# A change to a kernel

A Trainium2 kernel in raw Bass. Each change is traced through the code before it is run; then its result is given, and at the end why.

## The inputs

From the reference program:

~~~python
D_MODEL = 1024
BATCH = 1
SEQ = 256
DEPTH = 2
EPS = 1e-6
PLE_DIM = 256
N_BRANCHES = 4
CONV_CH = 512
CONV_K = 31
SSM_HEADS = 8
SSM_HEAD_DIM = 64
SSM_INNER = SSM_HEADS * SSM_HEAD_DIM
SSM_GROUPS = 2
SSM_STATE = 64
SSM_CONV = 5
SSM_CONV_CH = SSM_INNER + 2 * SSM_GROUPS * SSM_STATE
SSM_CHUNK = 128
ATT_PATTERNS = ((128, 1), (512, 4), (2048, 16))
ATT_GROUPS = len(ATT_PATTERNS)
ATT_HEADS = 8
ATT_HEAD_DIM = 64
ATT_WIDTH = ATT_HEADS * ATT_HEAD_DIM
REL_BUCKETS = 32
REL_MAX_DIST = 1024
FNET_GROUPS = 4
FNET_GROUP_DIM = 128
FNET_WIDTH = FNET_GROUPS * FNET_GROUP_DIM
FFN_DIM = 2816
N_EXPERTS = 8
TOP_K = 2
EXPERT_DIM = 3584
ATT_IN_COLS = 3 * ATT_GROUPS * ATT_WIDTH
CONV_IN_COLS = 2 * CONV_CH
SSM_IN_COLS = SSM_INNER + SSM_CONV_CH + 2 * SSM_HEADS
FNET_IN_COLS = FNET_WIDTH
OFF_CONV = ATT_IN_COLS
OFF_SSM = OFF_CONV + CONV_IN_COLS
OFF_FNET = OFF_SSM + SSM_IN_COLS
IN_COLS = OFF_FNET + FNET_IN_COLS
kernel_name = 'hybrid_parallel_mixer_encoder'
~~~

The reference program's inputs, by name, type and shape:

~~~text
x: float32 [1, 256, 1024]
p: float32 [2, 1, 256, 256]
rel_bias: float32 [32, 24]
norm_mix: float32 [2, 1024]
w_in: float32 [2, 1024, 7440]
conv_dw: float32 [2, 31, 512]
conv_dw_b: float32 [2, 512]
conv_ln_g: float32 [2, 512]
conv_ln_b: float32 [2, 512]
conv_out: float32 [2, 512, 1024]
ssm_conv_w: float32 [2, 5, 768]
ssm_conv_b: float32 [2, 768]
ssm_a_log: float32 [2, 2, 8]
ssm_dt_bias: float32 [2, 2, 8]
ssm_d: float32 [2, 8]
ssm_norm: float32 [2, 512]
ssm_out: float32 [2, 512, 1024]
attn_out: float32 [2, 512, 1024]
fnet_out: float32 [2, 512, 1024]
w_gate: float32 [2, 4, 1024, 1024]
b_gate: float32 [2, 4, 1024]
w_out: float32 [2, 1024, 1024]
norm_ffn: float32 [2, 1024]
ffn_w1: float32 [1, 1024, 2816]
ffn_w3: float32 [1, 1024, 2816]
ffn_w2: float32 [1, 2816, 1024]
moe_router: float32 [1, 1024, 8]
moe_w1: float32 [1, 8, 1024, 3584]
moe_w3: float32 [1, 8, 1024, 3584]
moe_w2: float32 [1, 8, 3584, 1024]
ple_gate: float32 [2, 1024, 1024]
ple_proj: float32 [2, 256, 1024]
final_norm: float32 [1024]
~~~

## The kernel

This version passes the check below. Parts that the changes do not touch are left out, as marked.

~~~python
from contextlib import ExitStack
import math
import numpy as np
import concourse.bass as bass
from concourse import mybir
F32 = mybir.dt.float32
F32R = mybir.dt.float32r
I32 = mybir.dt.int32
U32 = mybir.dt.uint32
ACT = mybir.ActivationFunctionType
ALU = mybir.AluOpType
AX_X = mybir.AxisListType.X
P = 128
D_MODEL = 1024
SEQ = 256
# ... lines 16 to 29 left out
FFN_DIM, N_EXPERTS, EXPERT_DIM = 2816, 8, 3584
# ... lines 31 to 35 left out
KT = D_MODEL // P
# ... lines 37 to 43 left out
BLK = 2048
RING = 6
COLS = BLK // KT
PROJ_BLOCKS = 29
BRANCH_BLOCKS = 6
MIX_BLOCKS = PROJ_BLOCKS + N_BRANCHES * BRANCH_BLOCKS + 4
MIX_ROUNDS = 10
DENSE_CHUNKS = FFN_DIM // COLS
EXP_CHUNKS = EXPERT_DIM // COLS
DENSE_ROUNDS = (3 * DENSE_CHUNKS + RING - 1) // RING
PASS_ROUNDS = 3 * EXP_CHUNKS // RING
PLE_BLOCKS = 5
LAYER0_ROUNDS = MIX_ROUNDS + DENSE_ROUNDS + 1
UNIT = BLK // 2
# ... lines 58 to 64 stand in the diff
_PARAMS = (("norm_mix", KT), ("norm_ffn", KT), ("final_norm", KT), ("b_gate", N_BRANCHES * KT),
           ("conv_dw", CONV_K * CT), ("conv_b", CT), ("ln_g", CT), ("ln_b", CT),
           ("ssm_w", SSM_CONV * XT), ("ssm_b", XT), ("ssm_norm", CT),
           ("ssm_d", SSM_HEADS), ("a_log", DT), ("dt_bias", DT),
           ("w_dt", KT * DT), ("router", KT * N_EXPERTS),
           ("p", PLE_DIM // P * SEQ))
AT = {}
PK = 0
for _name, _n in _PARAMS:
    AT[_name] = PK
    PK += _n
_CONSTS = (("ident", P), ("upto", P), ("from", P), ("before", P), ("ones", P), ("slots", P),
           ("dft_ch", 2 * P), ("dft_cos", TT * SEQ), ("dft_sin", TT * SEQ), ("experts", N_EXPERTS))
CAT = {}
# ... lines 79 to 95 left out
def trunk_program(nc, x, wm, wd, we, wp, pk_in, cst_in, onehot, relb, out):
    ctx = ExitStack()
    with ctx:
# ... lines 99 to 115 left out
        passes_sb = sb("passes", [P, 1], I32)
# ... lines 117 to 141 left out
        def view(buf, lo, shape, pattern, **sizes):
            n = int(np.prod(shape))
# ... lines 144 to 170 left out
        sca = sb("sca", [P, SEQ])
        lg = sb("lg", [P, TT, N_EXPERTS])
# ... lines 173 to 175 left out
        oh = sb("oh", [P, TT, 2, N_EXPERTS])
        comb = sb("comb", [P, TT, MAX_PASSES + 1])
        msk = sb("msk", [P, TT, N_EXPERTS])
        pos = sb("pos", [P, TT, MAX_PASSES + 1])
# ... lines 180 to 184 left out
        ps = ctx.enter_context(nc.psum_tensor("ps", [P, 8 * 512], F32))
        def bank(b, lo=0, n=512):
            return ps[:, 512 * b + lo:512 * b + lo + n]
# ... lines 188 to 271 left out
        s_rr = sem("passes_ready")
# ... lines 273 to 279 left out
        s_st = sem("scatter_transposed")
        s_stc = sem("scatter_copied")
        s_eo = sem("expert_out_tile")
        s_ea = sem("expert_out_added")
# ... lines 284 to 290 left out
        def load_block(eng, j, src, used=None):
            if used is not None:
                eng.wait_ge(*used)
            eng.dma_start(ring[:, j % RING, :], src).then_inc(s_loaded[j % RING], 16)
        def skip_block(eng, j, used):
            if used is not None:
# ... lines 297 to 313 left out
        def _(sp):
# ... lines 315 to 321 left out
            with sp.Fori(0, DEPTH) as l:
# ... lines 323 to 333 left out
                with sp.If(l < 1):
                    for j in range(RING):
                        load_block(sp, j, wd[j], first_used(j))
                    with sp.Fori(1, DENSE_CHUNKS // 2) as i:
# ... lines 338 to 344 left out
                with sp.Else():
                    for j in range(RING):
                        load_block(sp, j, we[j], first_used(j))
                    def load_round(i, n):
                        for j in range(FIRST_BLOCKS, FIRST_BLOCKS + RING):
                            load_block(sp, j, we[i * RING + j], split_used(i * RING + (n * RING + DENSE_BLOCKS + j)))
                    for j in range(RING, RING + FIRST_BLOCKS):
                        load_block(sp, j, we[j], split_used(DENSE_BLOCKS + j))
                    with sp.Fori(1, N_EXPERTS * PASS_ROUNDS) as i:
                        load_round(i, 0)
                    def finish(n):
                        at = DENSE_BLOCKS + n * PASS_ROUNDS * RING
                        for j in range(FIRST_BLOCKS, RING):
                            skip_block(sp, j, split_used(at + j))
                        load_ple(1, lambda j: split_used(at + RING + j) if j < FIRST_BLOCKS else None)
                    sp.wait_ge(s_rr, 1)
                    n = sp.value_load(passes_sb[0:1, 0:1], min_val=N_EXPERTS, max_val=MAX_PASSES)
                    with sp.If(n > N_EXPERTS):
                        with sp.Fori(0, N_EXPERTS * PASS_ROUNDS) as i:
                            load_round(i, N_EXPERTS * PASS_ROUNDS)
                        finish(MAX_PASSES)
                    with sp.Else():
                        finish(N_EXPERTS)
# ... lines 368 to 371 left out
        def _(pe):
# ... lines 373 to 476 left out
            def ssm_heads(l):
                with pe.Fori(0, 2) as i:
# ... lines 479 to 481 left out
                    for step in range(2):
                        n = l * SSM_HEADS + i * 4 + 2 * step
# ... lines 484 to 488 left out
                        for t in range(4):
                            query_key(l, i, 4 * step + t)
                        for g in range(SSM_GROUPS):
                            pe.wait_ge(s_mm, n + (g + 1))
                            for tt, parts in enumerate((((0, 0), (3, 0), (4, 1)), ((1, 0), (2, 1), (5, 1)))):
                                m = chain(bank(2 + g, tt * 64, 64), [mm_[:, g, b, :] for b, _ in parts],
                                          [xs[:, s, bass.ds(i * P + (step * 64 + g * 256), 64)] for _, s in parts])
# ... lines 496 to 562 left out
            def attention(l):
                with pe.Fori(0, HB) as i:
# ... lines 565 to 575 left out
            def branches(l):
                with pe.Fori(HB, N_BRANCHES) as b:
# ... lines 578 to 597 left out
            def dense():
                def up(c, slot, units):
                    if c is not None:
                        pe.wait_ge(s_hm, c)
                    for u in range(4):
                        pe.wait_ge(s_wl, units + (u + 1))
                        for k in (2 * u, 2 * u + 1):
                            if slot == 0 and c is None and k % 2 == 0:
# ... lines 606 to 612 left out
                def down(c, slot, units, par_, first=False, last=False):
# ... lines 614 to 622 left out
                up(None, 0, 0)
                up(1, 4, 4)
                down(0, 2, 8, 0, first=True)
                with pe.Fori(0, (DENSE_CHUNKS - 3) // 2) as i:
                    for c in range(2):
                        up(i * 2 + (c + 2), 4, i * 12 + (10 + 6 * c))
                        down(i * 2 + (c + 1), 2, i * 12 + (14 + 6 * c), (c + 1) % 2)
                c = DENSE_CHUNKS - 2
                up(c + 1, 4, 6 * c + 4)
                down(c, 2, 6 * c + 8, c % 2)
                down(c + 1, 4, 6 * c + 10, (c + 1) % 2, last=True)
            def route():
                pe.wait_ge(s_xn, 4 * KT)
                for tt in range(TT):
                    m = chain(bank(4, tt * N_EXPERTS, N_EXPERTS), [xn[:, k, tt * P:tt * P + P] for k in range(KT)],
                              [par("router", k * N_EXPERTS, N_EXPERTS) for k in range(KT)])
# ... lines 639 to 645 left out
                chain(bank(5, 0, N_EXPERTS), [con("before")], [msk[:, 0, :]])
                chain(bank(5, N_EXPERTS, N_EXPERTS), [con("ones"), con("before")], [msk[:, 0, :], msk[:, 1, :]])
                chain(bank(5, 2 * N_EXPERTS, N_EXPERTS), [con("ones")] * 2,
                      [msk[:, 0, :], msk[:, 1, :]]).then_inc(s_rp, 1)
                pe.wait_ge(s_xqc, 4)
            def experts(passes):
                pe.wait_ge(s_rr, 1)
                n_p = pe.value_load(passes_sb[0:1, 0:1], min_val=N_EXPERTS, max_val=MAX_PASSES)
                pe.reg_mov(passes, n_p)
# ... lines 655 to 662 left out
                def up_unit(cc, u, slot, units):
                    pe.wait_ge(s_wl, units + (u + 1))
                    for k in (2 * u, 2 * u + 1):
                        col = (k % 2) * 512
                        m = three(bank(cc % 2), both(xhi, xlo, slice(None), k, slice(0, P)),
# ... lines 668 to 670 left out
                def scatter(n, m_):
                    pe.wait_ge(s_ea, n * KT + (m_ + 1))
                    pe.matmul(bank(6 + m_ % 2, 0, SEQ), yx[:, m_ * P:m_ * P + P], sca[:, :],
                              start=True, stop=True).then_inc(s_eo, 1)
                gather(0)
                pe.wait_ge(s_stc, 1)
                for q in range(4):
                    pe.matmul(bank(4 + q // 2, (q % 2) * SEQ, SEQ), con("ident"), sca[:, :], start=True, stop=True)
                for u in range(4):
                    if u % 2 == 0:
                        pe.wait_ge(s_xl, 4 + u // 2 + 1)
                    up_unit(0, u, 0, DENSE_UNITS)
                with pe.Fori(0, n_p) as q:
                    c0 = q * EXP_CHUNKS + DENSE_CHUNKS
                    u0 = q * PASS_UNITS + (DENSE_UNITS + FIRST_UNITS)
                    def step(k, cc, between=None):
                        units = u0 + k * 6
                        pe.wait_ge(s_hm, c0 + k)
                        for u in range(4):
# ... lines 690 to 696 stand in the diff
                                for half in range(2):
                                    m = pe.transpose(bank(2 + cc % 2, half * P, P), gt[:, 0, half * P:half * P + P],
                                                     con("ident"))
                                m.then_inc(s_ht, 1)
                        if cc == EXP_CHUNKS - 2:
                            pe.wait_ge(s_stc, q + 2)
                            gather(q + 1)
                        if cc == 0:
                            pe.wait_ge(s_edc, q + 1)
                        pe.wait_ge(s_hl, c0 + k + 1)
                        for half in range(2):
                            pe.wait_ge(s_wl, units + (5 + half))
                            for col in range(0, D_MODEL, 512):
                                m = three(bank(4 + col // 512), both(hhi, hlo, slice(None), cc % 2, half, slice(0, P)),
                                          both(whi, wlo, slice(None), 2 + half, slice(col, col + 512)),
                                          cc == 0 and half == 0, cc == EXP_CHUNKS - 1 and half == 1)
                            m.then_inc(s_wu, 1)
                    step(0, 0)
                    pe.wait_ge(s_stc, q + 1)
# ... lines 716 to 722 stand in the diff
                        m = pe.transpose(bank(6, tt * P, P), gatw[:, tt, :], con("ident"))
                    m.then_inc(s_st, 1)
                    with pe.Fori(1, EXP_CHUNKS // 2 - 1) as i:
                        for c in range(2):
                            step(i * 2 + c, 2 + c)
                    step(EXP_CHUNKS - 2, EXP_CHUNKS - 2)
                    step(EXP_CHUNKS - 1, EXP_CHUNKS - 1)
                done = pe.snap(passes, min_val=N_EXPERTS, max_val=MAX_PASSES)
                pe.wait_ge(s_edc, done + 1)
                pe.wait_ge(s_stc, done + 1)
                for m_ in range(KT):
                    scatter(done, m_)
            def ple(l, passes):
                pe.wait_ge(s_h, l * 3 + 3)
                r = l * (LAYER0_ROUNDS - DENSE_ROUNDS) + pe.snap(passes, min_val=0, max_val=MAX_PASSES) * PASS_ROUNDS \
                    + l + (MIX_ROUNDS + DENSE_ROUNDS)
                wait_block(pe, r, 4)
                for m_ in range(KT):
                    if m_ % 2 == 0:
                        wait_block(pe, r, m_ // 2)
                    if m_ >= 2:
                        pe.wait_ge(s_pt, l * KT + (m_ - 1))
# ... lines 745 to 761 left out
            with pe.Fori(0, DEPTH) as l:
# ... lines 763 to 775 left out
                with pe.If(l < 1):
# ... lines 777 to 783 left out
        def _(act):
# ... lines 785 to 791 left out
            def project(l):
                base = l * N_PROJ
                def tile(t, dst, func=ACT.Copy, rows=(0, SEQ)):
# ... lines 795 to 819 left out
            def fnet(l):
                for g in range(FNET_GROUPS):
# ... lines 822 to 824 left out
                    act.activation(fa[:, g % 2, :, :], bank(4 + g % 2).rearrange("p (t c) -> p t c", t=TT),
                                   ACT.Copy).then_inc(s_f1c, 1)
# ... lines 827 to 829 left out
            def fnet_tokens(l, g):
                act.wait_ge(s_f2, l * FNET_GROUPS + (g + 1))
                act.activation(ybr[:, FNET * CT + g, :], bank(6 if g % 2 == 0 else 3, 0, SEQ),
                               ACT.Copy).then_inc(s_f2c, 1)
# ... lines 834 to 844 left out
            def ssm_heads(l):
                for tt in range(TT):
                    act.wait_ge(s_xt, l * TT + (tt + 1))
                    act.activation(xs[:, tt, :], bank(4 + tt), ACT.Copy).then_inc(s_xtc, 1)
                with act.Fori(0, 2) as i:
                    def query_key(t):
                        act.wait_ge(s_pj, l * N_PROJ + i * 12 + (T_Q + t + 1))
                        act.activation(qk[:, bass.ds(i * ATT_GROUPS + t // HP, 1), t % HP, :], bank(4 + t % 4, 0, SEQ),
                                       ACT.Copy).then_inc(s_pf, 1)
                    for step in range(2):
                        n = l * SSM_HEADS + i * 4 + 2 * step
                        for g in range(SSM_GROUPS):
                            query_key(4 * step + g)
                            act.wait_ge(s_hc, (n + g) * SSM_HC + SSM_HC)
                            act.activation(ex[:, g, :, :], ex[:, g, :, :], ACT.Exp).then_inc(s_ex, 1)
                        query_key(4 * step + 2)
                        query_key(4 * step + 3)
# ... lines 862 to 866 left out
                for c in range(CT):
                    m = act.activation(ybr[:, SSM * CT + c, :], bank(4 + c // 2, (c % 2) * SEQ, SEQ), ACT.Copy,
# ... lines 869 to 876 left out
            def pair(l, i, half):
# ... lines 878 to 882 left out
                def copy_t(u):
                    act.wait_ge(s_t, n + (u + 1))
                    act.activation(pt[:, u % 2, :], bank(2 * (u % 2), 0, GK), ACT.Copy).then_inc(s_tc, 1)
# ... lines 886 to 899 left out
            def attention(l):
                with act.Fori(0, HB) as i:
# ... lines 902 to 904 left out
                for j in range(2):
                    m = act.activation(ybr[:, ATT * CT + 2 * j:ATT * CT + 2 * j + 2, ::-1],
                                       bank(4 + j).rearrange("p (c t) -> p c t", c=2), ACT.Copy)
                m.then_inc(s_yba, 1)
            def branches(l):
                with act.Fori(HB, N_BRANCHES) as b:
                    for m_ in range(KT):
                        gate(l, b, m_)
            def high(units, first, u, r, j):
# ... lines 914 to 917 left out
                act.activation(whi[:, slot, :], ring[:, j % RING, lo:lo + UNIT], ACT.Copy).then_inc(s_wh, 1)
            def highs(units, first, n, r, j):
                for u in range(n):
                    high(units, first, u, r, j + (first % 2 + u) // 2)
            def dense():
                for k in range(4):
                    act.wait_ge(s_xn, 2 * KT)
                    act.activation(xhi[:, 2 * k:2 * k + 2, :], xn[:, 2 * k:2 * k + 2, :], ACT.Copy).then_inc(s_xh, 1)
                highs(0, 0, 8, MIX_ROUNDS, 0)
                def chunk(c, par_, n, units, r, j, first=False):
                    act.wait_ge(s_wu, (4 if first else c * 6 + 2) + SLOTS)
                    if not first:
                        act.wait_ge(s_hm, c)
                    act.activation(hs[:, :, :], ps[:, 0:1024].rearrange("p (b t) -> p b t", b=2)[:, :, 0:SEQ],
                                   ACT.Silu).then_inc(s_si, 1)
                    if n:
                        highs(units, 2, 1, r, j)
                    act.wait_ge(s_hm, c + 1)
                    act.activation(hhi[:, par_, :, :], hid[:, :, :], ACT.Copy).then_inc(s_hh, 1)
                    for u in range(1, n):
                        high(units, 2, u, r, j + u // 2)
                chunk(0, 0, 6, 8, MIX_ROUNDS, 4, first=True)
                with act.Fori(0, (DENSE_CHUNKS - 3) // 2) as i:
                    for c in range(2):
                        chunk(i * 2 + (c + 1), (c + 1) % 2, 6, i * 12 + (14 + 6 * c), i + MIX_ROUNDS, 7 + 3 * c)
                c = DENSE_CHUNKS - 2
                chunk(c, c % 2, 4, 8 + 6 * c, MIX_ROUNDS, 4 + 3 * c)
                chunk(c + 1, (c + 1) % 2, 0, 0, 0, 0)
            def route():
                act.wait_ge(s_rc, RC_EXP)
                act.activation(rt[:, :, 1:2], rt[:, :, 0:1], ACT.Exp).then_inc(s_re, 1)
                for j in range(4):
                    act.wait_ge(s_xq, j + 1)
                    tt, half = j // 2, j % 2
                    act.activation(mix[:, tt * 4 + half * 2:tt * 4 + half * 2 + 2, :],
                                   bank(2 * tt + half).rearrange("p (c t) -> p c t", c=2), ACT.Copy).then_inc(s_xqc, 1)
            def experts():
                act.wait_ge(s_rr, 1)
                n_p = act.value_load(passes_sb[0:1, 0:1], min_val=N_EXPERTS, max_val=MAX_PASSES)
                def tokens(n):
                    for j in range(2):
                        act.wait_ge(s_xg, n * 2 + (j + 1))
                        act.activation(xhi[:, 4 * j:4 * j + 4, 0:P], bank(6 + j).rearrange("p (c t) -> p c t", c=4),
                                       ACT.Copy).then_inc(s_xgc, 1)
                def sums(n):
                    act.wait_ge(s_wu, n * PASS_UNITS + (DENSE_UNITS + FIRST_UNITS + SLOTS))
                    act.activation(yx[:, :], ps[:, 4 * 512:6 * 512], ACT.Copy).then_inc(s_edc, 1)
# ... lines 965 to 987 stand in the diff
                    act.activation(sca[:, :], bank(6, 0, SEQ), ACT.Copy).then_inc(s_stc, 1)
                    with act.Fori(1, EXP_CHUNKS // 2 - 1) as i:
                        for c in range(2):
                            chunk(i * 2 + c, 2 + c, 4 + 3 * c, r + i)
# ... lines 992 to 998 stand in the diff
                    act.wait_ge(s_pl, l * KT + (KT + m_ + 1))
                    if m_ >= 2:
                        act.wait_ge(s_pt, l * KT + (m_ - 1))
                    act.activation(gs[:, m_ % 2, :], bank(2 * (m_ % 2) + 1, 0, SEQ), ACT.Sigmoid).then_inc(s_pg, 1)
            act.dma_start(relb_sb, relb).then_inc(s_relL, 16)
            act.dma_start(onehot_sb, onehot).then_inc(s_relL, 16)
            act.wait_ge(s_relT, 1)
            act.activation(rows_sb, ps[0:ATT_HEADS, 0:3 * 512].rearrange("p (g c) -> p g c", g=3),
                           ACT.Copy).then_inc(s_relC, 1)
            act.wait_ge(s_relC, 1)
            act.dma_start(scratch.ap(), rows_sb).then_inc(s_relW, 16)
            with act.Fori(0, DEPTH) as l:
                act.wait_ge(s_h, l * 3 + 1)
# ... lines 1012 to 1021 left out
                with act.If(l < 1):
# ... lines 1023 to 1029 left out
        def _(dve):
            def norm(k, gain):
                dve.wait_ge(s_ms, k + 1)
                dve.tensor_scalar(rms_t[:, 0, :], bank(7, 0, SEQ), 1.0 / D_MODEL, EPS, ALU.mult,
                                  ALU.add).then_inc(s_var, 1)
# ... lines 1035 to 1040 left out
            def depthwise(dst, src, taps, w, b, tiles, s, n):
                for tap in range(taps):
                    for c in range(tiles):
                        col = par(w, tap * tiles + c)
                        if tap == 0:
                            i = dve.tensor_scalar(dst[:, c, :], src[:, c, 0:SEQ], col, par(b, c), ALU.mult, ALU.add)
                        else:
                            dve.wait_ge(s, n + ((tap - 1) * tiles + c + 1))
                            i = dve.scalar_tensor_tensor(out=dst[:, c, :], in0=src[:, c, tap:tap + SEQ], scalar=col,
                                                         in1=dst[:, c, :], op0=ALU.mult, op1=ALU.add)
                        i.then_inc(s, 1)
            def ssm_conv(l):
                n = l * (XT * SSM_CONV)
                for c in range(XT):
                    dve.wait_ge(s_pf, l * N_PROJ + (T_XBC + c + 1))
                    for tap in range(SSM_CONV):
                        col = par("ssm_w", tap * XT + c)
                        if tap == 0:
                            i = dve.tensor_scalar(xbc[:, c, :], xbcp[:, c, 0:SEQ], col, par("ssm_b", c), ALU.mult, ALU.add)
                        else:
                            dve.wait_ge(s_xc, n + (c * SSM_CONV + tap))
                            i = dve.scalar_tensor_tensor(out=xbc[:, c, :], in0=xbcp[:, c, tap:tap + SEQ], scalar=col,
                                                         in1=xbc[:, c, :], op0=ALU.mult, op1=ALU.add)
                        i.then_inc(s_xc, 1)
            def time_steps(l):
# ... lines 1066 to 1074 left out
                for tt in range(TT):
                    i = dve.tensor_tensor(raw[:, tt, :], raw[:, tt, :], bias_t, ALU.add)
# ... lines 1077 to 1084 left out
                link(dve.tensor_scalar(dts[:, 4, :], dts[:, 3, :], 2.0, None, ALU.add))
# ... lines 1086 to 1089 left out
                for c in range(15, 1, -2):
                    link(dve.scalar_tensor_tensor(out=dts[:, 1, :], in0=dts[:, 1, :], scalar=1.0 / c,
                                                  in1=dts[:, 7, :], op0=ALU.add, op1=ALU.mult))
                link(dve.scalar_tensor_tensor(out=dts[:, 1, :], in0=dts[:, 1, :], scalar=1.0, in1=dts[:, 6, :],
                                              op0=ALU.add, op1=ALU.mult))
                link(dve.tensor_scalar(dts[:, 2, :], dts[:, 0, :], 0.0, None, ALU.max))
                dt_flat = dt_[:, :, :].rearrange("p t d -> p (t d)")
                link(dve.scalar_tensor_tensor(out=dt_flat, in0=dts[:, 1, :], scalar=2.0, in1=dts[:, 2, :],
                                              op0=ALU.mult, op1=ALU.add))
# ... lines 1099 to 1108 left out
            def conv_norm(l):
                dve.wait_ge(s_lns, l * 2 + 1)
                for c in range(CT):
                    i = dve.scalar_tensor_tensor(out=cvx[:, c, :], in0=bank(7, 0, SEQ), scalar=-1.0 / CONV_CH,
                                                 in1=cv[:, c, :], op0=ALU.mult, op1=ALU.add)
# ... lines 1114 to 1117 left out
                dve.tensor_scalar(rms_t[:, 0, :], bank(7, SEQ, SEQ), 1.0 / CONV_CH, EPS, ALU.mult,
                                  ALU.add).then_inc(s_lnc, 1)
# ... lines 1120 to 1135 left out
            def ssm_heads(l):
                with dve.Fori(0, SSM_HEADS // SSM_GROUPS) as hh:
# ... lines 1138 to 1140 left out
                    for g in range(SSM_GROUPS):
                        c0 = (n + g) * SSM_HC
                        dve.wait_ge(s_r, n + (g + 3))
                        for part in range(4):
                            dve.tensor_tensor_reduce(dg[:, part, :], bank(g, part * P, P), con("ident"), -1.0, 0.0, ALU.mult,
                                                     ALU.add, nb[:, g, part:part + 1]).then_inc(s_hc, 1)
                        dve.wait_ge(s_hc, c0 + 4)
                        dve.tensor_tensor(nb[:, g, 4:5], bank(g, P - 1, 1), nb[:, g, 0:1], ALU.add).then_inc(s_hc, 1)
                        dve.tensor_tensor(nb[:, g, 5:6], bank(g, 3 * P, 1), nb[:, g, 3:4], ALU.add).then_inc(s_hc, 1)
                        dve.wait_ge(s_hc, c0 + 6)
                        for b, (row, col) in enumerate(((0, 0), (1, 4), (1, 1), (2, 2), (2, 5), (3, 3))):
                            i = dve.tensor_scalar(ex[:, g, b, :], bank(g, row * P, P), nb[:, g, col:col + 1], 0.0,
                                                  ALU.add, ALU.min)
# ... lines 1154 to 1167 left out
            def head_y(l, hh, n, g):
                dve.wait_ge(s_y, n + (g + 1))
                for tt in range(TT):
                    i = dve.scalar_tensor_tensor(out=ys[:, tt, bass.ds(hh * 64 + g * 256, 64)],
                                                 in0=xs[:, tt, bass.ds(hh * 64 + g * 256, 64)],
                                                 scalar=pk[:, bass.ds(hh + (AT["ssm_d"] + g * 4), 1)],
                                                 in1=bank(2 + g, tt * 64, 64), op0=ALU.mult, op1=ALU.add)
                i.then_inc(s_yh, 1)
            def ssm_out(l):
# ... lines 1177 to 1180 left out
                for tt in range(TT):
                    if tt:
                        dve.wait_ge(s_yc, c0 + 1 + tt)
                    dve.tensor_tensor_reduce(ysq[:, :], ys[:, tt, :], ys[:, tt, :], 1.0, 0.0, ALU.mult, ALU.add,
                                             yst[:, tt:tt + 1]).then_inc(s_yc, 1)
                dve.wait_ge(s_yc, c0 + 3)
                dve.tensor_scalar(yst[:, 2:4], yst[:, 0:2], 1.0 / SSM_INNER, EPS, ALU.mult, ALU.add).then_inc(s_yc, 1)
# ... lines 1188 to 1193 left out
            def gated(l, b, m_):
# ... lines 1195 to 1198 left out
                dve.tensor_tensor(mix[:, m_, :], mix[:, m_, :], gt[:, m_ % 2, :], ALU.add).then_inc(s_bm, 1)
            def pair(l, i, half):
                n = l * UNITS + i * 8 + 4 * half
                def biased(u):
# ... lines 1203 to 1207 left out
                    dve.scalar_tensor_tensor(out=sa[:, u % 2, :], in0=bank(4, 0, GK),
                                             scalar=float(ATT_HEAD_DIM) ** -0.5, in1=bias[u // TT][:, u % TT, :],
                                             op0=ALU.mult, op1=ALU.add).then_inc(s_sb, 1)
# ... lines 1211 to 1241 left out
            def attention(l):
                dve.memset(mix[:, :, :], 0.0).then_inc(s_mz, 1)
                with dve.Fori(0, HB) as i:
# ... lines 1245 to 1247 left out
            def branches(l):
                with dve.Fori(HB, N_BRANCHES) as b:
# ... lines 1250 to 1252 left out
            def mix_out(l):
                for m_ in range(KT):
                    dve.wait_ge(s_wo, l * KT + (m_ + 1))
                    i = dve.tensor_tensor(h[:, m_, :], h[:, m_, :], bank(m_, 0, SEQ), ALU.add)
# ... lines 1257 to 1264 left out
            def lows(units, first, n, j):
                for u in range(n):
                    low(units, first, u, 0, j + (first % 2 + u) // 2)
            def dense():
# ... lines 1269 to 1272 left out
                lows(0, 0, 8, 0)
                def chunk(c, par_, n, units, j, first=False):
                    dve.wait_ge(s_si, c + 1)
                    if not first:
                        dve.wait_ge(s_hl, c)
                    dve.tensor_tensor(hid[:, :, :], hs[:, :, :],
                                      ps[:, 1024:2048].rearrange("p (b t) -> p b t", b=2)[:, :, 0:SEQ],
                                      ALU.mult).then_inc(s_hm, 1)
                    if n:
                        lows(units, 2, 1, j)
                    dve.wait_ge(s_hh, c + 1)
                    dve.tensor_tensor(hlo[:, par_, :, :], hid[:, :, :], hhi[:, par_, :, :],
                                      ALU.subtract).then_inc(s_hl, 1)
                    for u in range(1, n):
                        low(units, 2, u, 0, j + u // 2)
                chunk(0, 0, 6, 8, 4, first=True)
                with dve.Fori(0, (DENSE_CHUNKS - 3) // 2) as i:
                    for c in range(2):
                        chunk(i * 2 + (c + 1), (c + 1) % 2, 6, i * 12 + (14 + 6 * c), 7 + 3 * c)
                c = DENSE_CHUNKS - 2
                chunk(c, c % 2, 4, 8 + 6 * c, 4 + 3 * c)
                chunk(c + 1, (c + 1) % 2, 0, 0, 0)
                dve.wait_ge(s_wu, DENSE_UNITS + SLOTS)
                for m_ in range(KT):
                    i = dve.tensor_tensor(h[:, m_, :], h[:, m_, :], bank(4 + m_ // 2, (m_ % 2) * SEQ, SEQ), ALU.add)
                i.then_inc(s_h, 1)
            def route():
# ... lines 1300 to 1306 left out
                link(dve.tensor_copy(lg[:, :, :], bank(4, 0, TT * N_EXPERTS).rearrange("p (t e) -> p t e", t=TT)))
# ... lines 1308 to 1313 left out
                for tt in range(TT):
                    for c in range(2):
                        link(dve.tensor_scalar(oh[:, tt, c, :], con("experts", 0, N_EXPERTS), topf[:, tt, c:c + 1], None,
                                               ALU.is_equal))
                    link(dve.tensor_tensor(msk[:, tt, :], oh[:, tt, 0, :], oh[:, tt, 1, :], ALU.add))
                assert done == RC_MASK, done
                dve.wait_ge(s_re, 1)
                link(dve.tensor_scalar(rt[:, :, 2:3], rt[:, :, 1:2], 1.0, None, ALU.add))
                link(dve.reciprocal(rt[:, :, 3:4], rt[:, :, 2:3]))
                link(dve.tensor_tensor(rt[:, :, 4:5], rt[:, :, 3:4], rt[:, :, 1:2], ALU.mult))
                for tt in range(TT):
                    link(dve.tensor_scalar(comb[:, tt, 0:N_EXPERTS], oh[:, tt, 0, :], rt[:, tt, 3:4], None, ALU.mult))
                    link(dve.scalar_tensor_tensor(out=comb[:, tt, 0:N_EXPERTS], in0=oh[:, tt, 1, :], scalar=rt[:, tt, 4:5],
                                                  in1=comb[:, tt, 0:N_EXPERTS], op0=ALU.mult, op1=ALU.add))
                by_pass = comb[:, :, 0:MAX_PASSES].rearrange("p t (r e) -> p t r e", r=2)
                link(dve.tensor_copy(by_pass[:, :, 1, :], by_pass[:, :, 0, :]))
                link(dve.memset(comb[:, :, MAX_PASSES:], 0.0))
                link(dve.memset(pos[:, :, :], -1.0))
                dve.memset(sca[:, :], 0.0).then_inc(s_stc, 1)
                dve.wait_ge(s_rp, 1)
                first = pos[:, :, 0:N_EXPERTS]
                link(dve.tensor_scalar(first, bank(5, 0, TT * N_EXPERTS).rearrange("p (t e) -> p t e", t=TT),
                                       1.0, None, ALU.add))
                link(dve.tensor_tensor(first, first, msk[:, :, :], ALU.mult))
                link(dve.tensor_scalar(first, first, -1.0, None, ALU.add))
                link(dve.tensor_scalar(pos[:, :, N_EXPERTS:MAX_PASSES], first, -float(P), None, ALU.add))
                link(dve.tensor_reduce(cnt[:, 0:1], bank(5, 2 * N_EXPERTS, N_EXPERTS), AX_X, ALU.max))
                link(dve.tensor_scalar(cnt[:, 1:2], cnt[:, 0:1], float(P), float(N_EXPERTS), ALU.is_gt, ALU.mult))
                link(dve.tensor_scalar(cnt[:, 1:2], cnt[:, 1:2], float(N_EXPERTS), None, ALU.add))
                dve.tensor_copy(passes_sb[:, :], cnt[:, 1:2]).then_inc(s_rr, 1)
                dve.wait_ge(s_rr, 1)
            def experts():
                n_p = dve.value_load(passes_sb[0:1, 0:1], min_val=N_EXPERTS, max_val=MAX_PASSES)
                def one_hots(n):
                    for tt in range(TT):
                        i = dve.tensor_scalar(gat[:, tt, :], con("slots"), pos[:, tt, bass.ds(n, 1)], None, ALU.is_equal)
                    i.then_inc(s_g, 1)
                    dve.wait_ge(s_g, n + 1)
                    for tt in range(TT):
                        i = dve.tensor_scalar(gatw[:, tt, :], gat[:, tt, :], comb[:, tt, bass.ds(n, 1)], None, ALU.mult)
                    i.then_inc(s_gw, 1)
                def tokens(n):
                    for j in range(2):
# ... lines 1357 to 1393 stand in the diff
                        for c in range(2):
                            chunk(i * 2 + c, 2 + c, 4 + 3 * c)
# ... lines 1396 to 1404 stand in the diff
                for m_ in range(KT):
                    dve.wait_ge(s_pg, l * KT + (m_ + 1))
                    dve.tensor_tensor(mix[:, m_, :], gs[:, m_ % 2, :], bank(2 * (m_ % 2), 0, SEQ),
                                      ALU.mult).then_inc(s_pt, 1)
                dve.wait_ge(s_pt, l * KT + KT)
                dve.tensor_tensor(h[:, :, :], h[:, :, :], mix[:, :, :], ALU.add).then_inc(s_h, 1)
                dve.wait_ge(s_h, l * 3 + 4)
            dve.sem_inc(s_bm, 2)
            dve.sem_inc(s_ea, 2)
            dve.wait_ge(s_x, 16)
            dve.memset(cnt[:, 2:3], 0.0).then_inc(s_h, 1)
            dve.wait_ge(s_zero, 2)
            dve.wait_ge(s_cst, 16)
            with dve.Fori(0, DEPTH) as l:
# ... lines 1419 to 1431 left out
                with dve.If(l < 1):
# ... lines 1433 to 1437 left out
            norm(2 * DEPTH, "final_norm")
        @block.gpsimd
        def _(pool):
            for t in (glu, xbcp):
                pad = PAD if t is glu else SPAD
                pool.memset(t[:, :, 0:pad], 0.0)
                pool.memset(t[:, :, SEQ + pad:SEQ + 2 * pad], 0.0).then_inc(s_zero, 1)
            pool.wait_ge(s_zero, 2)
            pool.wait_ge(s_relW, 16)
            pool.wait_ge(s_cst, 16)
            def load_bias(l, i, slot):
                for tt in range(TT):
                    src = bass.AP(tensor=scratch.ap().tensor,
                                  offset=(i * 2 + slot) * (ATT_GROUPS * 2 * SEQ) + tt * P,
# ... lines 1452 to 1457 stand in the diff
                    pool.tensor_tensor(glu[:, 2 * pair:2 * pair + 2, PAD:PAD + SEQ], glu_a[:, pair, :, :],
                                       glu_s[:, pair, :, :], ALU.mult).then_inc(s_glu, 1)
                load_bias(l, 0, 0)
                with pool.Fori(0, SSM_HEADS // SSM_GROUPS) as hh:
                    pool.wait_ge(s_dtc, l * DTC + DTC)
                    n = l * SSM_HEADS + hh * 2
                    for g in range(SSM_GROUPS):
                        pool.wait_ge(s_r, n + (g + 1))
                        for d in range(2):
                            for tt in range(TT):
                                col = dta[:, tt, bass.ds(hh + (d * SSM_HEADS + g * 4), 1)]
                                k = pool.tensor_tensor(ua[:, g, 2 * d + tt, :], con("upto" if d == 0 else "from"),
                                                       col.to_broadcast([P, P]), ALU.mult)
                        k.then_inc(s_ua, 1)
                pool.wait_ge(s_f2, l * FNET_GROUPS + FNET_GROUPS)
                pool.sem_inc(s_step, 1)
                load_bias(l, 0, 1)
                with pool.Fori(0, HP) as i:
                    pool.wait_ge(s_pf, l * N_PROJ + N_PROJ)
                    n = l * UNITS + i * 4
                    pool.wait_ge(s_s, n + 1)
                    pool.wait_ge(s_yc, l * SSM_YC + 1)
                    for which in range(2):
                        src = qk[:, which * ATT_GROUPS:(which + 1) * ATT_GROUPS, bass.ds(i, 1), :]
                        dst = qkp[:, which, :, :].rearrange("p g (o t) -> p g o t", o=1)
                        pool.tensor_copy(dst[:, :, :, ::-1] if which == 0 else dst, src).then_inc(s_qkp, 1)
                    with pool.If(i < HP - 1):
                        for slot in range(2):
# ... lines 1486 to 1491 stand in the diff
def _rows(w):
    return w.reshape(-1, 2, P, D_MODEL).transpose(0, 2, 1, 3).reshape(-1, P, BLK)
def _swiglu_blocks(w1, w3, w2):
    f = w1.shape[1]
    up = np.stack([_cols(w, 0, f).reshape(-1, P, KT, COLS) for w in (w1, w3)], axis=3)
    return up.reshape(-1, P, 2, BLK).transpose(0, 2, 1, 3), _rows(w2)
def _dense_blocks(w1, w3, w2):
    up, down = _swiglu_blocks(w1, w3, w2)
    return np.concatenate([up[0]] + [b for c in range(1, len(up)) for b in (up[c], down[c - 1:c])] + [down[-1:]])
def _expert_blocks(w1, w3, w2):
# ... lines 1502 to 1508 stand in the diff
    xbc = OFF_SSM + SSM_INNER
    parts = conv + [_cols(w_in, xbc, OFF_DT), _cols(w_in, OFF_SSM, xbc),
                    _cols(w_in, OFF_FNET, OFF_FNET + FNET_WIDTH), _cols(w_in, 2 * OFF_CONV // 3, OFF_CONV),
                    _cols(w_in, 0, 2 * OFF_CONV // 3)]
    for b, where in enumerate(BRANCH_OF):
        gate = _cols(w_gate[where], 0, D_MODEL)
        o = _cols(branch_out[b], 0, D_MODEL, 512)
        parts += [gate[0:1], o[0:1], gate[1:3], o[1:2], gate[3:4]]
    return np.concatenate(parts + [_cols(w_out, 0, D_MODEL)])
def _per_partition(a):
    return a.reshape(-1, P).T
def _everywhere(a):
    return np.broadcast_to(a.reshape(1, -1), (P, a.size))
def _constants():
    t = np.arange(P)
    s = np.arange(SEQ)
    ch = 2 * np.pi * np.outer(t, t) / FNET_GROUP_DIM
    tk = 2 * np.pi * (np.outer(s, s) % SEQ) / SEQ
# ... lines 1527 to 1529 left out
    parts = {"ident": np.eye(P), "upto": t[:, None] <= t[None], "from": t[:, None] >= t[None],
             "before": t[:, None] < t[None], "ones": np.ones((P, P)), "slots": np.tile(t, (P, 1)),
             "dft_ch": np.concatenate([np.cos(ch), np.sin(ch)], 1), "dft_cos": tokens(np.cos(tk)) * norm,
             "dft_sin": -tokens(np.sin(tk)) * norm, "experts": np.tile(np.arange(N_EXPERTS), (P, 1))}
    return np.concatenate([np.asarray(parts[n], np.float64) for n, _ in _CONSTS], 1).astype(np.float32)
def _bucket_rows():
    oh = np.zeros((REL_BUCKETS + 1, ATT_GROUPS, 2 * SEQ), np.float32)
# ... lines 1537 to 1547 left out
def kernel(x, p, rel_bias, norm_mix, w_in, conv_dw, conv_dw_b, conv_ln_g, conv_ln_b, conv_out, ssm_conv_w,
# ... lines 1549 to 1553 left out
    (x, p, rel_bias, norm_mix, w_in, conv_dw, conv_dw_b, conv_ln_g, conv_ln_b, conv_out, ssm_conv_w,
     ssm_conv_b, ssm_a_log, ssm_dt_bias, ssm_d, ssm_norm, ssm_out, attn_out, fnet_out, w_gate, b_gate,
     w_out, norm_ffn, ffn_w1, ffn_w3, ffn_w2, moe_router, moe_w1, moe_w3, moe_w2, ple_gate, ple_proj,
     final_norm) = [np.asarray(a) for a in (
# ... lines 1558 to 1563 left out
    def params(l):
        parts = {
# ... lines 1566 to 1573 left out
            "router": _cols(moe_router[0], 0, N_EXPERTS, N_EXPERTS)[0],
            "p": by_token(p[l, 0]).reshape(P, -1)}
        return np.concatenate([parts[n] for n, _ in _PARAMS], 1)
    relb = np.concatenate([rel_bias, np.ones((1, rel_bias.shape[1]), rel_bias.dtype)])
    arrays = {
        "x_in": by_token(x[0]),
        "w_mixers": np.stack([_mixer_blocks(w_in[l], w_gate[l], (fnet_out[l], conv_out[l], ssm_out[l], attn_out[l]),
# ... lines 1581 to 1583 left out
        "w_ple": np.stack([np.concatenate([_cols(ple_gate[l], 0, D_MODEL), _rows(ple_proj[l])]) for l in range(DEPTH)]),
        "params": np.stack([params(l) for l in range(DEPTH)]),
# ... lines 1586 to 1589 left out
    arrays = {n: np.ascontiguousarray(a) for n, a in arrays.items()}
    nc = bacc.Bacc("TRN2", target_bir_lowering=False, num_devices=1)
    ins = [nc.dram_tensor(n, a.shape, mybir.dt.from_np(a.dtype), kind="ExternalInput").ap() for n, a in arrays.items()]
# ... lines 1593 to 1596 left out
~~~

## The check

Each version is built for the chip and then run in the instruction-level simulator with its race detector on. The run must end, and the outputs must be finite and agree with the reference within bounds. A version can fail by a data race, a semaphore race, a deadlock, NaN or inf, wrong values, a read of memory that it has not written, or a refusal by the build. The simulator fills memory that was never written with NaN and refuses most reads of bytes that still belong to an earlier tile.

## Change 1, to the kernel above

~~~diff
--- before.py
+++ after.py
@@ -58,7 +58,8 @@
 SLOTS = 6
 DENSE_UNITS, PASS_UNITS = 6 * DENSE_CHUNKS, 6 * EXP_CHUNKS
 DENSE_BLOCKS = 3 * DENSE_CHUNKS
-FIRST_BLOCKS, FIRST_UNITS = 2, 4
+FIRST_BLOCKS = 4
+FIRST_UNITS = 4
 MAX_PASSES = 2 * N_EXPERTS
 assert DENSE_UNITS % SLOTS == 0 and PASS_UNITS % SLOTS == 0
 assert MIX_BLOCKS <= MIX_ROUNDS * RING and PLE_BLOCKS < RING and 3 * EXP_CHUNKS % RING == 0
@@ -690,7 +691,7 @@
                             if cc == EXP_CHUNKS - 1 and u % 2 == 0:
                                 pe.wait_ge(s_xl, q * 2 + (6 + u // 2 + 1))
                             up_unit(cc + 1, u, 4, units)
-                            if cc == 1 and u < 2:
+                            if cc == 1:
                                 scatter(q, 2 + u)
                             if u == 1:
                                 pe.wait_ge(s_hm, c0 + k + 1)
@@ -716,7 +717,7 @@
                     scatter(q, 0)
                     scatter(q, 1)
                     step(1, 1)
-                    for m_ in range(4, KT):
+                    for m_ in range(6, KT):
                         scatter(q, m_)
                     pe.wait_ge(s_ea, q * KT + (KT + 2))
                     for tt in range(TT):
@@ -965,23 +966,23 @@
                 r0 = LAYER0_ROUNDS + MIX_ROUNDS
                 tokens(0)
                 highs(DENSE_UNITS, 0, 4, r0, 0)
+                highs(DENSE_UNITS + 4, 4, 4, r0, 2)
                 with act.Fori(0, n_p) as q:
                     c0 = q * EXP_CHUNKS + DENSE_CHUNKS
                     u0 = q * PASS_UNITS + (DENSE_UNITS + FIRST_UNITS)
                     r = q * PASS_ROUNDS + r0
-                    def chunk(k, cc, j, rr, n=6):
+                    def chunk(k, cc, j, rr):
                         act.wait_ge(s_wu, u0 + (SLOTS if cc == 0 else k * 6 + (SLOTS - 2)))
                         act.wait_ge(s_hm, c0 + k)
                         act.activation(hs[:, 0, :], bank(cc % 2, 0, SEQ), ACT.Silu).then_inc(s_si, 1)
-                        if cc == 0:
-                            sums(q)
                         highs(u0 + (k * 6 + 4), 2, 2, rr, j)
                         act.wait_ge(s_ht, c0 + k + (1 - DENSE_CHUNKS))
                         act.activation(hhi[:, cc % 2, :, 0:P], bank(2 + cc % 2, 0, SEQ).rearrange(
                             "p (h t) -> p h t", h=2), ACT.Copy).then_inc(s_hh, 1)
-                        for u in range(2, n):
+                        if cc == 0:
+                            sums(q)
+                        for u in range(2, 6):
                             high(u0 + (k * 6 + 4), 2, u, rr, j + u // 2)
-                    highs(u0, 4, 4, r, 2)
                     chunk(0, 0, 4, r)
                     chunk(1, 1, 7, r)
                     act.wait_ge(s_st, q + 1)
@@ -992,7 +993,7 @@
                     k = EXP_CHUNKS - 2
                     chunk(k, k, 4 + 3 * k, r)
                     tokens(q + 1)
-                    chunk(k + 1, k + 1, 7 + 3 * k, r, 2)
+                    chunk(k + 1, k + 1, 7 + 3 * k, r)
                 sums(n_p)
             def ple(l):
                 for m_ in range(KT):
@@ -1357,37 +1358,23 @@
                         dve.wait_ge(s_xgc, n * 2 + (j + 1))
                         dve.tensor_tensor(xlo[:, 4 * j:4 * j + 4, 0:P], bank(6 + j).rearrange("p (c t) -> p c t", c=4),
                                           xhi[:, 4 * j:4 * j + 4, 0:P], ALU.subtract).then_inc(s_xl, 1)
-                def add(n, m_):
-                    dve.wait_ge(s_eo, n * KT + (m_ + 1))
-                    if m_ == 0:
-                        dve.wait_ge(s_ea, n * KT + 2)
-                    dve.tensor_tensor(h[:, m_, :], h[:, m_, :], bank(6 + m_ % 2, 0, SEQ), ALU.add).then_inc(s_ea, 1)
                 one_hots(0)
                 tokens(0)
-                lows(DENSE_UNITS, 0, 4, 0)
+                lows(DENSE_UNITS, 0, 8, 0)
                 with dve.Fori(0, n_p) as q:
                     c0 = q * EXP_CHUNKS + DENSE_CHUNKS
                     u0 = q * PASS_UNITS + (DENSE_UNITS + FIRST_UNITS)
-                    def chunk(k, cc, j, n=6):
+                    def chunk(k, cc, j):
                         dve.wait_ge(s_si, c0 + k + 1)
                         dve.tensor_tensor(hid[:, 0, :], hs[:, 0, :], bank(cc % 2, SEQ, SEQ), ALU.mult).then_inc(s_hm, 1)
                         lows(u0 + (k * 6 + 4), 2, 2, j)
                         dve.wait_ge(s_hh, c0 + k + 1)
                         dve.tensor_tensor(hlo[:, cc % 2, :, 0:P], bank(2 + cc % 2, 0, SEQ).rearrange(
                             "p (h t) -> p h t", h=2), hhi[:, cc % 2, :, 0:P], ALU.subtract).then_inc(s_hl, 1)
-                        if cc == 0:
-                            add(q, 0)
-                            add(q, 1)
-                        if cc == 1:
-                            for m_ in range(4, KT):
-                                add(q, m_)
                         if cc == EXP_CHUNKS - 2:
                             one_hots(q + 1)
-                        for u in range(2, n):
+                        for u in range(2, 6):
                             low(u0 + (k * 6 + 4), 2, u, 0, j + u // 2)
-                            if cc == 0 and u in (3, 4):
-                                add(q, u - 1)
-                    lows(u0, 4, 4, 2)
                     chunk(0, 0, 4)
                     chunk(1, 1, 7)
                     with dve.Fori(1, EXP_CHUNKS // 2 - 1) as i:
@@ -1396,9 +1383,8 @@
                     k = EXP_CHUNKS - 2
                     chunk(k, k, 4 + 3 * k)
                     tokens(q + 1)
-                    chunk(k + 1, k + 1, 7 + 3 * k, 2)
-                for m_ in range(KT):
-                    add(n_p, m_)
+                    chunk(k + 1, k + 1, 7 + 3 * k)
+                dve.wait_ge(s_ea, n_p * KT + (KT + 2))
                 dve.memset(cnt[:, 3:4], 0.0).then_inc(s_h, 1)
             def ple(l):
                 dve.wait_ge(s_h, l * 3 + 3)
@@ -1452,6 +1438,14 @@
                                   ap=[[1, P], [2 * SEQ, ATT_GROUPS], [1, SEQ]])
                     dst = bias[slot][:, tt, :].rearrange("p (g k) -> p g k", g=ATT_GROUPS)
                     pool.dma_start(dst, src).then_inc(s_bia[slot], 16)
+            def add_experts():
+                pool.wait_ge(s_rr, 1)
+                n_p = pool.value_load(passes_sb[0:1, 0:1], min_val=N_EXPERTS, max_val=MAX_PASSES)
+                with pool.Fori(0, n_p + 1) as q:
+                    pool.wait_ge(s_ea, q * KT + 2)
+                    for m_ in range(KT):
+                        pool.wait_ge(s_eo, q * KT + (m_ + 1))
+                        pool.tensor_tensor(h[:, m_, :], h[:, m_, :], bank(6 + m_ % 2, 0, SEQ), ALU.add).then_inc(s_ea, 1)
             with pool.Fori(0, DEPTH) as l:
                 for pair in range(2):
                     pool.wait_ge(s_pf, l * N_PROJ + (4 * pair + 4))
@@ -1486,6 +1480,8 @@
                             pool.wait_ge(s_sb, n + (2 * slot + 2))
                             pool.sem_inc(s_step, 1)
                             load_bias(l, i + 1, slot)
+                with pool.If(l > 0):
+                    add_experts()
 def _cols(w, c0, c1, width=COLS):
     k = w.shape[0] // P
     return w[:, c0:c1].reshape(k, P, (c1 - c0) // width, width).transpose(2, 1, 0, 3).reshape(-1, P, k * width)
@@ -1502,7 +1498,7 @@
     parts = [_swiglu_blocks(*w) for w in zip(w1, w3, w2)]
     up = [u for p in parts for u in p[0]]
     down = [d for p in parts for d in p[1]]
-    return np.concatenate([up[0]] + [b for c in range(len(up)) for b in (up[(c + 1) % len(up)], down[c][None])])
+    return np.concatenate(up[0:2] + [b for c in range(len(up)) for b in (down[c][None], up[(c + 2) % len(up)])])
 def _mixer_blocks(w_in, w_gate, branch_out, w_out):
     c = OFF_CONV
     conv = [_cols(w_in, c + o, c + o + COLS) for o in (0, CONV_CH, COLS, CONV_CH + COLS)]
~~~

### Trace

1. The hunks in order.
- Constants: `FIRST_BLOCKS` goes 2 to 4; `FIRST_UNITS` stays 4.
- PE `step`: at `cc == 1` scatters run for all four `u` (m_ 2..5). The later loop starts at 6, on banks 6 and 7, `s_eo`, `s_ea`.
- ACT `experts`: units 4..7 of the first pass move before the loop, `sums(q)` moves below the `hhi` copy, and the parameter `n` goes (`whi`, `s_wh`, `yx`, `s_edc`).
- DVE `experts`: `add` and its calls go; `lows(..., 0, 8, 0)` replaces 4+4; a final wait on `s_ea` is added.
- Pool: new `add_experts` takes over the adds into `h`, with operand `bank(6 + m_ % 2, 0, SEQ)`, under `If(l > 0)`.
- Host: the order of `_expert_blocks`.

2. Constants. COLS = 2048 // 8 = 256, DENSE_CHUNKS = 11, EXP_CHUNKS = 14, PASS_ROUNDS = 42/6 = 7, DENSE_UNITS = 66, PASS_UNITS = 84, DENSE_BLOCKS = 33. One block is two units, so an up-projection is 2 blocks or 4 units, and a down-projection is 1 block or 2 units.

3. Does the weight order still match its consumers? The old order is up0, up1, down0, up2, down1, ..., up0, down111. The new order is up0, up1, down0, up2, down1, ..., up0, down111, up1. The common prefix is identical and two blocks of up1 are appended: 4 + 3·112 = 340 blocks. The loads are `we[0..5]`, then `range(RING, RING + FIRST_BLOCKS)` = 6..9, then rounds i = 1..55 of 6i+4..6i+9. The last index is 339, inside 340. With two passes per expert, round i = 0 reloads 4..9, which is down0, up2, and so on, after the wrapped up0, up1. The order agrees.

4. Do units and ring slots agree? For q = 0, ACT converts units 66..69 from j = 0, 1 and 70..73 from j = 2, 3. Then `chunk(0, 0, 4, r)` uses `u0 + 4` = 74 with j = 4 (down0), and u = 2..5 with j = 5, 6 (up2). PE `step(0, 0)` reads `units` = 70 for up1 and waits `units + (5 + half)` = 75, 76 for down0. These match. At the end of a pass k = 13: `chunk` now makes all six units, 70+82 = 152..157. The next pass has u0 = 154, so its up1 units are 154..157, exactly those that were made at the top of the loop before. DVE `lows(DENSE_UNITS, 0, 8, 0)` takes blocks 0..3 in the same way. On the last pass the two additional up1 blocks are what the constant 4 loads, so the counts close.

5. Can the early conversions of units 70..73 deadlock? With six slots, 72 and 73 reuse the slots of 66 and 67. PE frees those in `up_unit(0, u, 0, DENSE_UNITS)`, which needs `xhi` and `xlo` from both `tokens(0)` calls. Those precede the conversions on ACT and DVE. The bodies of `high` and `low` are left out, so their exact waits are not seen; the printed order gives no cycle.

6. Does moving `sums(q)` make a cycle? PE waits `s_edc >= q + 1` at `cc == 0` before its down matmuls. ACT now needs `s_ht` first, which PE raises at its `if u == 1` branch, before the `s_edc` wait. That transpose waits `s_hm` of c0+k+1, raised by DVE after `s_si`, which ACT already raised. DVE's `hlo` needs `s_hh`, raised before `sums`. `sums(0)` waits `s_wu` 66+4+6 = 76, the same lead as the surrounding waits. No cycle in the printed lines.

7. Scatter accounting. Per q, PE issues m_ = 0, 1, then 2..5 inside `step(1, 1)`, then 6, 7: eight, in order. Each waits `n * KT + (m_ + 1)` on `s_ea`, which starts at 2 through `dve.sem_inc(s_ea, 2)`. Scatter 2 needs 3, hence add 0 done; scatter 7 needs 8, hence add 5 done. Banks 6 and 7 alternate, so each bank is reused only after its add. `pe.wait_ge(s_ea, q * KT + (KT + 2))` then holds the transposes into bank 6 until the eighth add. After the loop `scatter(done, m_)` gives the last eight, matching Pool's `n_p + 1` trips and DVE's final wait on n_p·8 + 10.

8. Removed waits. DVE's `add` carried `s_eo` and, at m_ == 0, `s_ea >= n*KT + 2`; Pool carries both. Its start is gated by `pool.wait_ge(s_rr, 1)`, and `passes_sb` is written before `s_rr`. The initial two increments of `s_ea` are by DVE, earlier on the chain to `s_rr`. `h` is updated tile by tile after `s_eo`, far after the norm reads before `route`. The final DVE increment of `s_h` follows all adds. Synchronisation of the moved work therefore closes.

9. Is each new operand legal on its engine? The new line is `pool.tensor_tensor(h[:, m_, :], h[:, m_, :], bank(6 + m_ % 2, 0, SEQ), ALU.add)`. `bank` is defined as `ps[:, 512 * b + lo:512 * b + lo + n]`, and `ps` comes from `nc.psum_tensor("ps", [P, 8 * 512], F32)`. So `in1` is a PSUM operand read by GpSimd. The Trainium skill's page on PSUM says that GpSimd has no PSUM read or write port, and that an operation there with a PSUM operand fails the back end's verifier.

10. Could some printed line turn this operand into an SBUF one? The scatter writes `bank(6 + m_ % 2, 0, SEQ)` with `pe.matmul`, which can only target PSUM, and Pool reads those same bytes directly; no copy into SBUF stands between. Every printed Pool compute in the base (`glu`, `ua`, `qkp`, `memset`) uses SBUF tensors. The instruction is emitted statically inside `If(l > 0)`, so it is built whatever the runtime branch does.

11. Weighing. Block order, units, slots and semaphore counts of the change balance in the printed lines. The Pool read of banks 6 and 7 is not permitted by the hardware, depends on no schedule, and is met when the kernel is built, before any simulated access. The forecast is a refusal by the build at the `pool.tensor_tensor` in `add_experts`.

Verdict before the run: the build refuses it (chance of passing: 3 in 100).

### Result

The version was refused by the build.

~~~text
ValueError: I-7501 (InstTensorTensor): ins[1], tensor 'ps', is in PSUM, which the Pool engine (nc.gpsimd) cannot read or write, and the compiler refuses it. Issue this instruction on nc.vector or nc.scalar, or give it a tensor in SBUF
  line 1590, in kernel: trunk_program(nc, *ins, out)
  line 1425, in trunk_program: @block.gpsimd
  line 1484, in _: add_experts()
  line 1448, in add_experts: pool.tensor_tensor(h[:, m_, :], h[:, m_, :], bank(6 + m_ % 2, 0, SEQ), ALU.add).then_inc(s_ea, 1)
~~~

## Why change 1 failed

Another version passed the same check. Against the failing version (the hunks that bear on the fault; 3 others are left out):

~~~diff
--- before.py
+++ after.py
@@ -1358,6 +1361,11 @@
                         dve.wait_ge(s_xgc, n * 2 + (j + 1))
                         dve.tensor_tensor(xlo[:, 4 * j:4 * j + 4, 0:P], bank(6 + j).rearrange("p (c t) -> p c t", c=4),
                                           xhi[:, 4 * j:4 * j + 4, 0:P], ALU.subtract).then_inc(s_xl, 1)
+                def add(n, m_):
+                    dve.wait_ge(s_eo, n * KT + (m_ + 1))
+                    if m_ == 0:
+                        dve.wait_ge(s_ea, n * KT + 2)
+                    dve.tensor_tensor(h[:, m_, :], h[:, m_, :], bank(6 + m_ % 2, 0, SEQ), ALU.add).then_inc(s_ea, 1)
                 one_hots(0)
                 tokens(0)
                 lows(DENSE_UNITS, 0, 8, 0)
@@ -1368,23 +1376,29 @@
                         dve.wait_ge(s_si, c0 + k + 1)
                         dve.tensor_tensor(hid[:, 0, :], hs[:, 0, :], bank(cc % 2, SEQ, SEQ), ALU.mult).then_inc(s_hm, 1)
                         lows(u0 + (k * 6 + 4), 2, 2, j)
+                        for m_ in {1: (0, 1, 2, 3), 2: (6, 7)}.get(k if k is cc else None, ()):
+                            add(q, m_)
                         dve.wait_ge(s_hh, c0 + k + 1)
                         dve.tensor_tensor(hlo[:, cc % 2, :, 0:P], bank(2 + cc % 2, 0, SEQ).rearrange(
                             "p (h t) -> p h t", h=2), hhi[:, cc % 2, :, 0:P], ALU.subtract).then_inc(s_hl, 1)
                         if cc == EXP_CHUNKS - 2:
+                            dve.wait_ge(s_st, q + 1)
                             one_hots(q + 1)
                         for u in range(2, 6):
                             low(u0 + (k * 6 + 4), 2, u, 0, j + u // 2)
-                    chunk(0, 0, 4)
-                    chunk(1, 1, 7)
-                    with dve.Fori(1, EXP_CHUNKS // 2 - 1) as i:
+                            if k is cc and k == 1 and u in (3, 4):
+                                add(q, u + 1)
+                    for k in range(4):
+                        chunk(k, k, 4 + 3 * k)
+                    with dve.Fori(2, EXP_CHUNKS // 2 - 1) as i:
                         for c in range(2):
-                            chunk(i * 2 + c, 2 + c, 4 + 3 * c)
+                            chunk(i * 2 + c, 4 + c, 4 + 3 * c)
                     k = EXP_CHUNKS - 2
                     chunk(k, k, 4 + 3 * k)
                     tokens(q + 1)
                     chunk(k + 1, k + 1, 7 + 3 * k)
-                dve.wait_ge(s_ea, n_p * KT + (KT + 2))
+                for m_ in range(KT):
+                    add(n_p, m_)
                 dve.memset(cnt[:, 3:4], 0.0).then_inc(s_h, 1)
             def ple(l):
                 dve.wait_ge(s_h, l * 3 + 3)
@@ -1438,14 +1452,6 @@
                                   ap=[[1, P], [2 * SEQ, ATT_GROUPS], [1, SEQ]])
                     dst = bias[slot][:, tt, :].rearrange("p (g k) -> p g k", g=ATT_GROUPS)
                     pool.dma_start(dst, src).then_inc(s_bia[slot], 16)
-            def add_experts():
-                pool.wait_ge(s_rr, 1)
-                n_p = pool.value_load(passes_sb[0:1, 0:1], min_val=N_EXPERTS, max_val=MAX_PASSES)
-                with pool.Fori(0, n_p + 1) as q:
-                    pool.wait_ge(s_ea, q * KT + 2)
-                    for m_ in range(KT):
-                        pool.wait_ge(s_eo, q * KT + (m_ + 1))
-                        pool.tensor_tensor(h[:, m_, :], h[:, m_, :], bank(6 + m_ % 2, 0, SEQ), ALU.add).then_inc(s_ea, 1)
             with pool.Fori(0, DEPTH) as l:
                 for pair in range(2):
                     pool.wait_ge(s_pf, l * N_PROJ + (4 * pair + 4))
@@ -1480,8 +1486,6 @@
                             pool.wait_ge(s_sb, n + (2 * slot + 2))
                             pool.sem_inc(s_step, 1)
                             load_bias(l, i + 1, slot)
-                with pool.If(l > 0):
-                    add_experts()
 def _cols(w, c0, c1, width=COLS):
     k = w.shape[0] // P
     return w[:, c0:c1].reshape(k, P, (c1 - c0) // width, width).transpose(2, 1, 0, 3).reshape(-1, P, k * width)
~~~

The call that the message names is in `add_experts`: `pool.tensor_tensor(h[:, m_, :], h[:, m_, :], bank(6 + m_ % 2, 0, SEQ), ALU.add)`. `bank` slices `ps`, which comes from `nc.psum_tensor("ps", [P, 8 * 512], F32)`, so `ins[1]` is PSUM memory holding the scatter's matmul output. The rule comes from the message, which says that the Pool engine cannot read or write PSUM. The skill page on PSUM states the same of GpSimd: no PSUM read or write port. No event order matters. `add_experts()` sits in the Pool block under `If(l > 0)`, a runtime branch whose body is traced in any case, and the builder stops at this instruction (I-7501).

In the kernel before the change the same sum stood in DVE's `add`, and the Vector engine may read PSUM; one of its two tensor inputs, `h`, is in SBUF. The change moved it to Pool without moving the data.

The repair deletes `add_experts` and its call, and brings back `add(n, m_)` on `dve` with the same banks and the same waits on `s_eo` and `s_ea`. It is called within chunks 1 and 2 of each pass, and eight more times as `add(n_p, m_)` after the loop. This cures the fault: the illegal operand is gone and the sum is still made.

On a chip. The build refuses this version, so no program exists and nothing reaches a chip.

The trace in hindsight. The forecast was right. Step 9 decided it, tracing `bank` to `nc.psum_tensor` and applying the engine rule; step 10 found no copy into SBUF between `scatter` and the Pool read and saw that the runtime branch does not shield the instruction. Recounted: 4 + 3·112 = 340 blocks with last index 339, units 74 and 152..157, `sums(0)` at 76, and the last `s_ea` wait at 8·`n_p` + 10. The printed hunks of the passing version keep DVE's `lows(DENSE_UNITS, 0, 8, 0)` and its unit numbers, so its pass supports steps 3 and 4; three of its hunks are left out, so whether it also keeps the moved `sums(q)` of step 6 is not shown. Step 5 leaned on the left-out bodies of `high` and `low`, and step 8 on the unprinted norm reads before `route`. The Pool ordering of steps 7 and 8 was not run.

To carry over. When a change moves an instruction to Pool, trace each operand through helpers such as `bank` to its allocation: an operand in PSUM is refused at build, even under a runtime `If` and with all semaphore waits carried over.
